# PEER expert-matrix stage: one-hot tiles shared between ScalarE and VectorE over three buffers, and the closing norms of the paired sample blocks moved ahead of the last block

A Trainium2 kernel in raw Bass, reviewed for correctness before it was run.

## The reference

~~~python
import math
import jax, jax.numpy as jnp
from jax import lax
import numpy as np
D_MODEL = 2048
BATCH = 1
SEQ = 128
DEPTH = 1
DEC_BATCH = 1
DEC_SEQ = 512
PAST_LEN = 128
GRID_W = 64
HEAD_DIM = 128
GQA_Q_HEADS = D_MODEL // 256
GQA_KV_HEADS = GQA_Q_HEADS // 4
GQA_GROUP = GQA_Q_HEADS // GQA_KV_HEADS
DIFF_HEADS = D_MODEL // 512
DIFF_V_DIM = 2 * HEAD_DIM
GQA_Q_W = GQA_Q_HEADS * HEAD_DIM
GQA_KV_W = GQA_KV_HEADS * HEAD_DIM
DIFF_QK_W = DIFF_HEADS * 2 * HEAD_DIM
DIFF_V_W = DIFF_HEADS * DIFF_V_DIM
GATE_W = 2 * D_MODEL
PROJ_W = GQA_Q_W + 2 * GQA_KV_W + 2 * DIFF_QK_W + DIFF_V_W + GATE_W
Q_BLOCK = 128
ROPE_THETA = 10000.0
ROPE_PAIRS_PER_AXIS = HEAD_DIM // 4
PEER_HEADS = 8
PEER_N_KEYS = 128
PEER_N_EXPERTS = PEER_N_KEYS * PEER_N_KEYS
PEER_QUERY_DIM = 256
PEER_HALF = PEER_QUERY_DIM // 2
PEER_TOPK = 16
PEER_TOKEN_BLOCK = 128
NORM_EPS = 1e-6
kernel_name = "hybrid_gqa_diffattn_peer_diffusion_step"
def rms_norm(x, g):
    xf = x.astype(jnp.float32)
    y = xf * lax.rsqrt(jnp.mean(xf * xf, axis=-1, keepdims=True) + NORM_EPS)
    return (y * g.astype(jnp.float32)).astype(x.dtype)
def axial_rope_tables(n_tokens):
    rows = n_tokens // GRID_W
    row = jnp.repeat(jnp.arange(rows, dtype=jnp.float32), GRID_W)
    col = jnp.tile(jnp.arange(GRID_W, dtype=jnp.float32), rows)
    inv = ROPE_THETA ** (-jnp.arange(ROPE_PAIRS_PER_AXIS, dtype=jnp.float32) / ROPE_PAIRS_PER_AXIS)
    ar = row[:, None] * inv
    ac = col[:, None] * inv
    ang = jnp.concatenate([ar, ar, ac, ac], axis=-1)
    return jnp.cos(ang), jnp.sin(ang)
def apply_rope(x, cos, sin):
    shape = (1, cos.shape[0]) + (1,) * (x.ndim - 3) + (cos.shape[1],)
    c = cos.reshape(shape).astype(x.dtype)
    s = sin.reshape(shape).astype(x.dtype)
    x1, x2, x3, x4 = jnp.split(x, 4, axis=-1)
    rot = jnp.concatenate([-x2, x1, -x4, x3], axis=-1)
    return x * c + rot * s
def gqa_attention(q, k, v):
    B, Tq = q.shape[:2]
    nb = Tq // Q_BLOCK
    qb = q.reshape(B, nb, Q_BLOCK, GQA_KV_HEADS, GQA_GROUP, HEAD_DIM).transpose(1, 0, 2, 3, 4, 5)
    scale = HEAD_DIM ** -0.5
    def block(qblk):
        s = jnp.einsum('bqhgd,bkhd->bhgqk', qblk, k, preferred_element_type=jnp.float32) * scale
        p = jax.nn.softmax(s, axis=-1).astype(v.dtype)
        return jnp.einsum('bhgqk,bkhd->bqhgd', p, v)
    o = lax.map(block, qb)
    return o.transpose(1, 0, 2, 3, 4, 5).reshape(B, Tq, GQA_Q_W)
def diff_attention(q, k, v, lam):
    B, Tq = q.shape[:2]
    nb = Tq // Q_BLOCK
    qb = q.reshape(B, nb, Q_BLOCK, DIFF_HEADS, 2, HEAD_DIM).transpose(1, 0, 2, 3, 4, 5)
    scale = HEAD_DIM ** -0.5
    def block(qblk):
        s = jnp.einsum('bqhcd,bkhcd->bhcqk', qblk, k, preferred_element_type=jnp.float32) * scale
        p = jax.nn.softmax(s, axis=-1)
        a = (p[:, :, 0] - lam * p[:, :, 1]).astype(v.dtype)
        return jnp.einsum('bhqk,bkhe->bqhe', a, v)
    o = lax.map(block, qb)
    return o.transpose(1, 0, 2, 3, 4).reshape(B, Tq, DIFF_HEADS, DIFF_V_DIM)
def peer_layer(h, w_query, sub_keys, expert_u, expert_v):
    B, T, D = h.shape
    n = B * T
    xt = h.reshape(n, D)
    q = (xt @ w_query).reshape(n, PEER_HEADS, 2, PEER_HALF)
    s = jnp.einsum('nhcd,hckd->nhck', q, sub_keys, preferred_element_type=jnp.float32)
    s1, i1 = lax.top_k(s[:, :, 0], PEER_TOPK)
    s2, i2 = lax.top_k(s[:, :, 1], PEER_TOPK)
    cand_s = (s1[..., :, None] + s2[..., None, :]).reshape(n, PEER_HEADS, PEER_TOPK * PEER_TOPK)
    cand_i = (i1[..., :, None] * PEER_N_KEYS + i2[..., None, :]).reshape(n, PEER_HEADS, PEER_TOPK * PEER_TOPK)
    top_s, pos = lax.top_k(cand_s, PEER_TOPK)
    idx = jnp.take_along_axis(cand_i, pos, axis=-1)
    wts = jax.nn.softmax(top_s, axis=-1)
    nb = n // PEER_TOKEN_BLOCK
    def block(args):
        xb, ib, wb = args
        u = jnp.take(expert_u, ib, axis=0)
        a = jax.nn.gelu(jnp.einsum('nd,nhkd->nhk', xb, u, preferred_element_type=jnp.float32), approximate=False)
        coef = (a * wb).astype(xb.dtype)
        return jnp.einsum('nhk,nhkd->nd', coef, jnp.take(expert_v, ib, axis=0))
    out = lax.map(block, (xt.reshape(nb, PEER_TOKEN_BLOCK, D),
                          idx.reshape(nb, PEER_TOKEN_BLOCK, PEER_HEADS, PEER_TOPK),
                          wts.reshape(nb, PEER_TOKEN_BLOCK, PEER_HEADS, PEER_TOPK)))
    return out.reshape(B, T, D)
def trunk_layer(x, cond, p, layer_idx, rope=None, ctx=None):
    B, T, _ = x.shape
    mod = jax.nn.silu(cond) @ p['w_ada'] + p['b_ada']
    sh1, sc1, g1, sh2, sc2, g2 = [m[:, None, :] for m in jnp.split(mod, 6, axis=-1)]
    h = rms_norm(x, p['norm1_g']) * (1 + sc1) + sh1
    z = h @ p['w_in']
    sizes = (GQA_Q_W, GQA_KV_W, GQA_KV_W, DIFF_QK_W, DIFF_QK_W, DIFF_V_W, GATE_W)
    points = np.cumsum(sizes)[:-1].tolist()
    q_g, k_g, v_g, q_d, k_d, v_d, gate_logits = jnp.split(z, points, axis=-1)
    q_g = rms_norm(q_g.reshape(B, T, GQA_Q_HEADS, HEAD_DIM), p['q_norm_g'])
    k_g = rms_norm(k_g.reshape(B, T, GQA_KV_HEADS, HEAD_DIM), p['k_norm_g'])
    v_g = v_g.reshape(B, T, GQA_KV_HEADS, HEAD_DIM)
    q_d = q_d.reshape(B, T, DIFF_HEADS, 2, HEAD_DIM)
    k_d = k_d.reshape(B, T, DIFF_HEADS, 2, HEAD_DIM)
    v_d = v_d.reshape(B, T, DIFF_HEADS, DIFF_V_DIM)
    own = (k_g, v_g, k_d, v_d)
    if rope is None:
        keys_g, vals_g, keys_d, vals_d = own
    else:
        cos, sin = rope
        q_g = apply_rope(q_g, cos, sin)
        q_d = apply_rope(q_d, cos, sin)
        ck_g, cv_g, ck_d, cv_d = ctx
        keys_g = jnp.concatenate([apply_rope(k_g, cos, sin), ck_g], axis=1)
        vals_g = jnp.concatenate([v_g, cv_g], axis=1)
        keys_d = jnp.concatenate([apply_rope(k_d, cos, sin), ck_d], axis=1)
        vals_d = jnp.concatenate([v_d, cv_d], axis=1)
    o_g = gqa_attention(q_g, keys_g, vals_g)
    lam_init = 0.8 - 0.6 * math.exp(-0.3 * layer_idx)
    lam = (jnp.exp(jnp.sum((p['lq1'] * p['lk1']).astype(jnp.float32)))
           - jnp.exp(jnp.sum((p['lq2'] * p['lk2']).astype(jnp.float32))) + lam_init)
    o_d = diff_attention(q_d, keys_d, vals_d, lam)
    o_d = (rms_norm(o_d, p['subln_g']) * (1 - lam_init)).reshape(B, T, DIFF_V_W)
    gate_a, gate_b = jnp.split(jax.nn.sigmoid(gate_logits), 2, axis=-1)
    merged = gate_a * (o_g @ p['w_branch_a']) + gate_b * (o_d @ p['w_branch_b'])
    x = x + g1 * (merged @ p['w_out'])
    h2 = rms_norm(x, p['norm2_g']) * (1 + sc2) + sh2
    x = x + g2 * peer_layer(h2, p['peer_w_query'], p['peer_sub_keys'], p['peer_u'], p['peer_v'])
    return x, own
def setup_inputs(seed: int = 0) -> dict:
    key = jax.random.key(seed)
    ks = jax.random.split(key, 32)
    f32 = jnp.float32
    D = D_MODEL
    def nrm(k, shape, scale):
        return jax.random.normal(k, shape, f32) * scale
    return {
        'x_prompt': nrm(ks[0], (BATCH, SEQ, D), 1.0),
        'x_sample': nrm(ks[1], (DEC_BATCH, DEC_SEQ, D), 1.0),
        'c': nrm(ks[2], (DEC_BATCH, D), 1.0),
        'cache_gqa_k': nrm(ks[3], (DEC_BATCH, DEPTH, PAST_LEN, GQA_KV_HEADS, HEAD_DIM), 1.0),
        'cache_gqa_v': nrm(ks[4], (DEC_BATCH, DEPTH, PAST_LEN, GQA_KV_HEADS, HEAD_DIM), 1.0),
        'cache_diff_k': nrm(ks[5], (DEC_BATCH, DEPTH, PAST_LEN, DIFF_HEADS, 2, HEAD_DIM), 1.0),
        'cache_diff_v': nrm(ks[6], (DEC_BATCH, DEPTH, PAST_LEN, DIFF_HEADS, DIFF_V_DIM), 1.0),
        'c_ctx': nrm(ks[7], (D,), 1.0),
        'w_ada': nrm(ks[8], (DEPTH, D, 6 * D), 0.5 * D ** -0.5),
        'b_ada': nrm(ks[9], (DEPTH, 6 * D), 0.01),
        'norm1_g': 1.0 + nrm(ks[10], (DEPTH, D), 0.02),
        'norm2_g': 1.0 + nrm(ks[11], (DEPTH, D), 0.02),
        'w_in': nrm(ks[12], (DEPTH, D, PROJ_W), D ** -0.5),
        'q_norm_g': 1.0 + nrm(ks[13], (DEPTH, HEAD_DIM), 0.02),
        'k_norm_g': 1.0 + nrm(ks[14], (DEPTH, HEAD_DIM), 0.02),
        'lambda_q1': nrm(ks[15], (DEPTH, HEAD_DIM), 0.1),
        'lambda_k1': nrm(ks[16], (DEPTH, HEAD_DIM), 0.1),
        'lambda_q2': nrm(ks[17], (DEPTH, HEAD_DIM), 0.1),
        'lambda_k2': nrm(ks[18], (DEPTH, HEAD_DIM), 0.1),
        'diff_subln_g': 1.0 + nrm(ks[19], (DEPTH, DIFF_V_DIM), 0.02),
        'w_branch_a': nrm(ks[20], (DEPTH, GQA_Q_W, D), GQA_Q_W ** -0.5),
        'w_branch_b': nrm(ks[21], (DEPTH, DIFF_V_W, D), DIFF_V_W ** -0.5),
        'w_out': nrm(ks[22], (DEPTH, D, D), D ** -0.5),
        'peer_w_query': nrm(ks[23], (DEPTH, D, PEER_HEADS * PEER_QUERY_DIM), D ** -0.5),
        'peer_sub_keys': nrm(ks[24], (DEPTH, PEER_HEADS, 2, PEER_N_KEYS, PEER_HALF), PEER_HALF ** -0.5),
        'peer_u': nrm(ks[25], (DEPTH, PEER_N_EXPERTS, D), D ** -0.5),
        'peer_v': nrm(ks[26], (DEPTH, PEER_N_EXPERTS, D), PEER_HEADS ** -0.5),
        'final_norm_g': 1.0 + nrm(ks[27], (D,), 0.02),
    }
def reference(x_prompt, x_sample, c, cache_gqa_k, cache_gqa_v, cache_diff_k, cache_diff_v,
              c_ctx, w_ada, b_ada, norm1_g, norm2_g, w_in, q_norm_g, k_norm_g,
              lambda_q1, lambda_k1, lambda_q2, lambda_k2, diff_subln_g,
              w_branch_a, w_branch_b, w_out, peer_w_query, peer_sub_keys, peer_u, peer_v,
              final_norm_g):
    rope = axial_rope_tables(x_sample.shape[1])
    xp = x_prompt
    xs = x_sample
    new_k_g, new_v_g, new_k_d, new_v_d = [], [], [], []
    for l in range(DEPTH):
        p = {
            'w_ada': w_ada[l], 'b_ada': b_ada[l], 'norm1_g': norm1_g[l], 'norm2_g': norm2_g[l],
            'w_in': w_in[l], 'q_norm_g': q_norm_g[l], 'k_norm_g': k_norm_g[l],
            'lq1': lambda_q1[l], 'lk1': lambda_k1[l], 'lq2': lambda_q2[l], 'lk2': lambda_k2[l],
            'subln_g': diff_subln_g[l], 'w_branch_a': w_branch_a[l], 'w_branch_b': w_branch_b[l],
            'w_out': w_out[l], 'peer_w_query': peer_w_query[l], 'peer_sub_keys': peer_sub_keys[l],
            'peer_u': peer_u[l], 'peer_v': peer_v[l],
        }
        xp, (k_g, v_g, k_d, v_d) = trunk_layer(xp, c_ctx[None, :], p, l)
        new_k_g.append(k_g)
        new_v_g.append(v_g)
        new_k_d.append(k_d)
        new_v_d.append(v_d)
        ctx = (cache_gqa_k[:, l], cache_gqa_v[:, l], cache_diff_k[:, l], cache_diff_v[:, l])
        xs, _ = trunk_layer(xs, c, p, l, rope=rope, ctx=ctx)
    y_prompt = rms_norm(xp, final_norm_g)
    y_sample = rms_norm(xs, final_norm_g)
    new_gqa_k = jnp.stack(new_k_g, axis=1)
    new_gqa_v = jnp.stack(new_v_g, axis=1)
    new_diff_k = jnp.stack(new_k_d, axis=1)
    new_diff_v = jnp.stack(new_v_d, axis=1)
    return (y_prompt, y_sample, new_gqa_k, new_gqa_v, new_diff_k, new_diff_v)
_drawn_inputs = setup_inputs
def setup_inputs(seed=0):
    import zlib
    import numpy as np
    out = dict(_drawn_inputs(seed))
    spreads = {}
    factors = {'cache_gqa_k': 8.0,
     'cache_gqa_v': 8.0,
     'b_ada': 4.183,
     'norm1_g': 2.928,
     'norm2_g': 6.502,
     'q_norm_g': 8.0,
     'k_norm_g': 2.854,
     'lambda_q1': 5.671,
     'lambda_k1': 6.016,
     'lambda_q2': 5.544,
     'lambda_k2': 4.753,
     'diff_subln_g': 8.0,
     'final_norm_g': 7.875,
     'cache_diff_k': 8.0,
     'cache_diff_v': 8.0}
    for name, (base, spread) in spreads.items():
        noise = np.random.default_rng([zlib.crc32(name.encode()), seed]).standard_normal(out[name].shape)
        drawn = base * np.exp(spread * noise) if base else spread * noise
        out[name] = __import__('jax').numpy.asarray(drawn.astype(out[name].dtype))
    for name, factor in factors.items():
        out[name] = (out[name] * factor).astype(out[name].dtype)
    return out
~~~

## The kernel before

This version passed the check below.

Parts that the change does not touch are left out, as marked.

~~~python
import math
from contextlib import ExitStack, contextmanager
import numpy as np
import concourse.bass as bass
from concourse import mybir
D = 2048
SEQ = 128
DEC_SEQ = 512
PAST = 128
GRID_W = 64
HD = 128
QH, KVH, DH = 8, 2, 4
VD = 2 * HD
P = 128
KT = D // P
NB = (SEQ + DEC_SEQ) // P
SB = DEC_SEQ // P
CH = 512
PROJ_W = QH * HD + 2 * KVH * HD + 2 * DH * 2 * HD + DH * VD + 2 * D
QG0, KG0, VG0 = 0, QH * HD, (QH + KVH) * HD
QD0 = (QH + 2 * KVH) * HD
KD0 = QD0 + 2 * DH * HD
VD0 = KD0 + 2 * DH * HD
ZW = VD0 + DH * VD
NKH = KVH + 2 * DH
VW = KVH * HD + DH * VD
ADA_CH, QKV_CH, DCH = 6 * D // CH, ZW // CH, D // CH
ADA_W = 2 * CH
ADA_PR = 6 * D // ADA_W
ADA_FIRST = 18
DEPTH = (2, 4, 4)
GROUP = (1, 1, SB - 1)
ATT_BLOCKS = (1, SB)
WS = 3
HALF = KT // 2 * CH
QKV_HALVES, GROUP_HALVES = 2 * QKV_CH, 10 * DCH
H_QKV = (2 * ADA_CH, 2 * ADA_CH + QKV_HALVES + GROUP_HALVES)
EARLY_HALVES = 4
H_BR = (H_QKV[0] + QKV_HALVES, H_QKV[1] + QKV_HALVES - EARLY_HALVES, H_QKV[1] + QKV_HALVES + GROUP_HALVES - EARLY_HALVES)
H_OUT = tuple(h + 6 * DCH for h in H_BR)
H_QRY = tuple(h + 2 * DCH for h in H_OUT)
# ... lines 42 to 62 left out
RING_AT = first_order()
A_QKV, A_ATT = ADA_FIRST, ADA_FIRST + QKV_CH
A_BR = A_ATT + 6
A_OUT = A_BR + 2 * DCH
A_QRY = A_OUT + DCH
U_QKV = (0, QKV_CH + 6 * DCH)
U_BR = (QKV_CH, U_QKV[1] + SB * QKV_CH, U_QKV[1] + SB * QKV_CH + 6 * DCH)
U_OUT = tuple(u + 4 * DCH * g for u, g in zip(U_BR, GROUP))
U_QRY = tuple(u + DCH * g for u, g in zip(U_OUT, GROUP))
T_O = (NB, NB + 3, NB + 6)
T_M = tuple(t + g for t, g in zip(T_O, GROUP))
T_H = tuple(t + g for t, g in zip(T_M, GROUP))
EPS = 1e-6
SCALE = HD ** -0.5
LAM_INIT = 0.8 - 0.6 * math.exp(-0.3 * 0)
NEG = -3.0e38
PH, NK, TOPK = 8, 128, 16
STEPS = NB * PH
RING = 4
LAST = GROUP[2]
UR = 10
LR = RING + 3
PAIR = 2
STEPS_U = PAIR * PH
QUAD = 4
HOTS = P // QUAD
U_EARLY = WS * HALF // D
NQ = 4
EARLY = 13
VR_0 = 6
DOTS_FIRST = 10
# ... lines 94 to 114 left out
def build(nc, I, O):
    f32, u32 = mybir.dt.float32, mybir.dt.uint32
    ALU, ACT, AX = mybir.AluOpType, mybir.ActivationFunctionType, mybir.AxisListType
    ds = bass.ds
    mod = nc.dram_tensor("mod_rows", (2, 6 * D), f32).ap()
    zs = nc.dram_tensor("z_blocks", (NB, P, ZW), f32).ap()
    osd = nc.dram_tensor("o_blocks", (NB, P, D), f32).ap()
    x1d = nc.dram_tensor("x1_blocks", (NB, P, D), f32).ap()
    vsd = nc.dram_tensor("v_sums", (P, D), f32).ap()
    scd = nc.dram_tensor("scores", (P, STEPS * VD), f32).ap()
# ... lines 125 to 146 left out
    with ctx:
        def sb(name, shape, dt=f32):
            return ctx.enter_context(nc.sbuf_tensor(name, shape, dt))
        def sem(name):
            return ctx.enter_context(nc.semaphore(name))
# ... lines 152 to 163 left out
        ps = ctx.enter_context(nc.psum_tensor("ps", [P, 8 * 512], f32))
# ... lines 165 to 169 left out
        def bg(lo, n):
            return big[:, lo:lo + n]
        def zn(lo, n):
            return zone[:, lo:lo + n]
        def bank(b, n=512):
            return ps[:, b * 512:b * 512 + n]
        def wk(lo, n):
# ... lines 177 to 194 left out
        KTB, PTBS = A1, (A1 + NKH * P, A1 + 6400)
        merged = [zn(CH * i, CH) for i in (1, 2, 3, 5)]
        KBS, QBS = (G0 + 4 * D + 256, W0 + HALF), (G0 + 4 * D + 256, W0 + HALF + 2 * VW)
# ... lines 198 to 201 left out
        QZ, QT = A1, A1 + NB * CH + 2 * CH
# ... lines 203 to 216 left out
        LATE_AT = (2 * PH - 2) * 2 * TOPK
# ... lines 218 to 222 left out
        early_raw = [bg(G0 + CH * j, CH) for j in range(2)]
        o_nat = (ac(A1 + 3 * D, D), zn(D, D), zn(0, D))
        def stay(c, lb):
            if c == DCH - 1:
                return zn(lb * CH, CH)
            places = [ac(A1 + 3 * D + CH * j, CH) for j in range(4)] + [zn(3 * CH, CH), zn(7 * CH, CH), zt[:, 3], zt[:, 4], qts[:, :]]
            return places[c * LAST + lb]
        def u_slot(i):
            return bg((i % UR) * D, D)
        pair_small = (zt_f[:, 4 * CH:5 * CH], qts[:, :])
        pair_ids = [t[:, 0:2 * P].rearrange("p (c n) -> p c n", c=2) for t in pair_small]
        pair_dots, pair_wts = [t[:, 2 * P:3 * P] for t in pair_small], [t[:, 3 * P:4 * P] for t in pair_small]
        turned_3 = (zt_f[:, 0:3 * P], zt_f[:, 4 * CH:4 * CH + 3 * P])
        def hot(n):
            return zn(n % 2 * CH * 2, CH * 2).rearrange("p (t c e) -> p t c e", t=QUAD, c=2)
        def coef_slot(b, q):
            first = (ac(0, D), ac(D, D), ac(2 * D, D), ac(3 * D, D), ac(A1, D), ac(A1 + 3 * D, D), acc, hcur)
            return bg(q * D, D) if b else first[q]
        def coef_tile(b, i):
            return coef_slot(b, i // TOPK)[:, i % TOPK * P:(i % TOPK + 1) * P]
        def coef_runs(b):
            return ((bg(0, PH * D), 0, P),) if b else ((ac(0, 5 * D), 0, 80), (ac(A1 + 3 * D, D), 80, 96), (bg(10 * D, 2 * D), 96, P))
        def row_slot(i):
            return (misc[:, :], zt_f[:, 0:D], zn(0, D))[i % 3]
        R3_SLOTS = (bg(8 * D, D), bg(9 * D, D), zn(D, D), coef_slot(0, 0), coef_slot(1, 0), coef_slot(0, 1), coef_slot(1, 1))
        R3 = 2 * TOPK * PH
        r3_turns = [i % 3 if i < 64 else (i - 64) % 5 if i < 124 else (i - 124) % 7 for i in range(R3)]
        acc_3, h_3 = ac(A1 + D, D), ac(A1 + 2 * D, D)
        x1_end, gate_end, gain_end = (coef_slot(0, 2), coef_slot(0, 3), coef_slot(0, 4)), coef_slot(1, 2), coef_slot(1, 3)
        y_end = (coef_slot(0, 5), coef_slot(1, 4))
        END_AT = 100
        def r3_fills(i):
# ... lines 255 to 260 left out
        def v_slot_0(n):
            return (slot(0), slot(1), slot(2), slot(3), hcur, bg(WS * HALF - D, D))[n % VR_0]
        idx_0, wts_0, dots_0, coef_0, coef_t0, idx_f0 = [zn(3328 + P * i, P) for i in range(6)]
        idx_t0 = idx_f0.bitcast(u32)
        spread_0 = [bg(G0 + 4 * D + 1024 * i, 1024) for i in range(2)]
# ... lines 266 to 291 left out
               for s in range(2)]
        each = dict(br=sem("g_br_ready"), g1=sem("g_g1"), ou=sem("g_ou_ready"), ou_st=[sem(f"g_ou_st{i}") for i in range(4)],
                    tq=sem("g_tq"), te=sem("g_te"), sk=sem("g_sk"), se=sem("g_se"), sc_st=[sem(f"g_sc_st{i}") for i in range(4)])
        grp = [dict(grp[s], again=again, before=before, **each) for s, again, before in ((0, 0, 0), (0, 1, 1), (1, 0, 2))]
        early_in = [sem(f"early_in{j}") for j in range(3)]
        ring_free = sem("ring_free")
        u_in, v_in = [sem(f"u_in{i}") for i in range(UR)], [sem(f"v_in{i}") for i in range(VR_0)]
        ring_in = [sem(f"ring_in{i}") for i in range(RING)]
        u_free = sem("u_free")
        hot_ok, built, c_ok = sem("hot_ok"), sem("built"), sem("c_ok")
        row_in, row_done = [sem(f"row_in{i}") for i in range(3)], sem("row_done")
        r3_free = sem("r3_free")
        late_in = ring_in + v_in[:LR - RING]
        r3_in = ring_in + v_in[LR - RING:]
        idx_ok, idx_tr, idx_t_ok = sem("idx_ok"), sem("idx_tr"), sem("idx_t_ok")
        coef_ok, coef_tr, spread_ok = sem("coef_ok"), sem("coef_tr"), sem("spread_ok")
        coef_t_ok = sem("coef_t_ok")
        sum_ok, sum_st = sem("sum_ok"), sem("sum_st")
        vq_free = sem("vq_free")
        sc_in, sel_ready, tk_neg, tk_exp, ge_done = sem("sc_in"), sem("sel_ready"), sem("tk_neg"), sem("tk_exp"), sem("ge_done")
        fa_in = sem("fa_in")
        f_ms, f_rs, y_ready, y_out, kv_out = sem("f_ms"), sem("f_rs"), sem("y_ready"), sem("y_out"), sem("kv_out")
        block = ctx.enter_context(nc.Block())
        def block_of(g, lb):
            return (SB, 0, 1 + lb)[g]
        Z0 = (0, QKV_CH)
        NORMED = 3
        ZTS = (2, 2, 3)
        def zo(p, c, lb):
            return zn(lb * CH, CH) if p and c >= QKV_CH - 2 else ac(QZ + lb * CH, CH)
        def ada_bank(p):
            return 2 if p >= 4 else (0, 2, 4, 0)[p]
        def score_at(p, sc):
            return (sc % 2) * (1024 if p else 512)
        KBUF = 4
        ORDER = ((SB,), (1, 2, 3, 0))
        QBANKS = ((4, 5, 6, 7), (4, 5, 6, 2))
# ... lines 329 to 340 left out
        def choice_behind(m):
            return m // TOPK + 1 if m % TOPK == 4 and m // TOPK + 1 < PH else None
        TOKENS_AT = (3, 5, 7, 9, 11, 13, 15, 17, 19, 21, 22, 24, 25, 27, 28, 30, 32)
        def tokens_behind(b, sc):
            first = EARLY + 32 * b
            lo, hi = (0, TOKENS_AT[0]) if sc is None else TOKENS_AT[sc:sc + 2]
            return range(min(first + lo, P), min(first + hi, P))
        STEPS_3 = LAST * PH
        def hots_behind(t, k):
            if PH < t <= PH + 4:
                return [(0, (t - PH - 1) * 8 + k - 8)] if k >= 8 else []
            if t == STEPS_U:
                return [(1, n) for n in range(3 * k - 3, 3 * k) if 0 <= n < HOTS]
            return []
        def done_output(sc):
            return sc if sc < 8 else 8 + (sc - 9) // 2 if sc % 2 else None
        @block.sync
        def _(sp):
            final_row = I["final_norm_g"].rearrange("(a n) -> a n", a=1).to_broadcast([P, D])
            def half(n, i, step, ap):
                sp.wait_ge(w_free, n + 1 + i * step)
                sp.nop(nofuse=True)
                sp.dma_start(w[:, n % WS], ap).then_inc(w_in_sem[n % WS], 16)
            def part(t, h, at):
# ... lines 365 to 442 left out
            def attention(p):
                a = att[p]
                T, blocks = (SB + 1, SB) if p else (1, 1)
                QB = QBS[p]
# ... lines 447 to 495 left out
            for g in range(3):
# ... lines 497 to 507 left out
                if g == 1:
                    sp.wait_ge(sum_st, 16 * NQ * NQ)
                    sp.wait_ge(mm_done, U_BR[1] + 2)
                    sp.dma_start(acc, vsd).then_inc(fa_in, 16)
                    sp.dma_start(ac(A1 + 2 * D, D), x1d[SB]).then_inc(fa_in, 16)
                    sp.dma_start(skn.rearrange("p (c d) -> p c d", c=2 * PH), sub).then_inc(sk_in, 16)
                if g == 2:
# ... lines 515 to 548 left out
                if g == 1:
                    sp.wait_ge(mm_done, U_OUT[1])
                    sp.dma_start(ac(A1, D), final_row).then_inc(fa_in, 16)
                    sp.wait_ge(sk_t, 8)
                    ada_rows(ADA_PR)
                    sp.dma_start(ac(A1 + 3 * D, D), mod[1:2, 5 * D:6 * D].to_broadcast([P, D])).then_inc(fa_in, 16)
                sp.wait_ge(t_done, 4 * (T_M[g] + n))
                def norm2_rows():
# ... lines 557 to 559 left out
                if g == 0:
                    ada_rows(6)
                sp.dma_start(zn(0, D), mod[cnd:cnd + 1, 2 * D:3 * D].to_broadcast([P, D])).then_inc(G["g1"], 16)
                if g < 2:
                    sp.dma_start(zn(D, D), xs[0] if g else xp[0]).then_inc(G["xt"][0], 16)
                else:
                    sp.dma_start(gain, I["norm2_g"].to_broadcast([P, D])).then_inc(s["row"], 16)
                for c in range(DCH):
# ... lines 568 to 581 left out
                    if g < 2 and c == 1:
                        sp.wait_ge(mm_done, U_OUT[g])
                        sp.wait_ge(sk_t, 4 * (g + 1))
                        if g == 1:
                            sp.wait_ge(y_ready, 1)
                            sp.dma_start(yp[0], ac(A1 + 2 * D, D)).then_inc(y_out, 16)
                        else:
# ... lines 589 to 593 left out
                for c in range(DCH):
# ... lines 595 to 599 left out
                    if g == 1 and c == 1:
                        sp.wait_ge(s["h"], 4 * (R + 1))
                        sp.wait_ge(att[1]["st"], 16 * LAST)
                        for lb in range(2):
                            sp.dma_start(o_nat[lb], osd[block_of(2, lb)]).then_inc(grp[2]["nat"][lb], 16)
# ... lines 605 to 614 left out
                    for v in range(first, last):
                        sp.wait_ge(G["se"], B * DCH + v + 1)
                        at = (STEP0[g] + PH * (v % n) + 2 * (v // n)) * VD
                        sp.dma_start(scd[:, at:at + CH], zn((v % 4) * CH, CH)).then_inc(G["sc_st"][v % 4], 16)
            sp.wait_ge(ring_free, RING + 2 * PH * 2 * TOPK)
            sp.dma_start(fin_x, x1d[0]).then_inc(fa_in, 16)
            sp.dma_start(fin_gate, mod[0:1, 5 * D:6 * D].to_broadcast([P, D])).then_inc(fa_in, 16)
            sp.dma_start(fin_gain, final_row).then_inc(fa_in, 16)
            sp.wait_ge(y_ready, 2)
            sp.dma_start(ys[0], fin_x).then_inc(y_out, 16)
            for i in range(4):
                sp.wait_ge(grp[2]["sc_st"][i], 16 * (GROUP[2] + grp[2]["before"]))
            for i in range(P):
                if i < 3:
                    (lambda: None, lambda: sp.wait_ge(c_ok, HOTS), lambda: sp.wait_ge(built, PAIR * HOTS))[i]()
                else:
                    sp.wait_ge(row_done, i - 2)
                sp.dma_start(row_slot(i), ev[i * NK:(i + 1) * NK, :]).then_inc(row_in[i % 3], 16)
                if i == END_AT:
                    for lb in range(LAST):
                        sp.dma_start(x1_end[lb], x1d[1 + lb]).then_inc(fa_in, 16)
                    sp.dma_start(gate_end, mod[0:1, 5 * D:6 * D].to_broadcast([P, D])).then_inc(fa_in, 16)
                    sp.dma_start(gain_end, final_row).then_inc(fa_in, 16)
            for n, (lb, y) in enumerate(((2, x1_end[2]), (0, y_end[0]), (1, y_end[1]))):
                sp.wait_ge(y_ready, 3 + n)
                sp.dma_start(ys[1 + lb], y).then_inc(y_out, 16)
            sp.wait_ge(y_out, 16 * (2 + LAST))
        @block.gpsimd
        def _(pool):
            pool.dma_start(small[:, 0:16], I["c"].rearrange("a (p t) -> (a p) t", p=P)).then_inc(cond_in, 16)
            pool.dma_start(small[:, 16:32], I["c_ctx"].rearrange("(p t) -> p t", p=P)).then_inc(cond_in, 16)
            def bias(p):
                pool.dma_start(ada_st[p % 2], I["b_ada"][:, p * ADA_W:(p + 1) * ADA_W].to_broadcast([2, ADA_W])).then_inc(bias_in[p % 2], 16)
            bias(0)
            bias(1)
            for n, v in enumerate(("lambda_q1", "lambda_k1", "lambda_q2", "lambda_k2")):
                pool.dma_start(misc[:, n * HD:(n + 1) * HD], I[v].to_broadcast([P, HD])).then_inc(rows_in, 16)
            nc.gpsimd.memset(ident[:, :], 0.0).then_inc(mats, 1)
            pool.wait_ge(mats, 1)
            nc.gpsimd.affine_select(out=ident[:, :], in_=ident[:, :], compare_op=ALU.not_equal, fill=1.0, base=0,
                                    pattern=[[-1, P]], channel_multiplier=1).then_inc(mats, 1)
            nc.gpsimd.iota(iota16[:, :], pattern=[[1, TOPK]], base=0, channel_multiplier=0,
                           allow_small_or_imprecise_dtypes=True).then_inc(mats, 1)
            nc.gpsimd.iota(iota128[:, :], pattern=[[1, P]], base=0, channel_multiplier=0,
                           allow_small_or_imprecise_dtypes=True).then_inc(mats, 1)
            for p in range(ADA_PR):
                pool.wait_ge(ada_sum, p + 1)
# ... lines 662 to 734 left out
            for t in range(PH):
# ... lines 736 to 739 left out
                for k in range(2 * TOPK):
# ... lines 741 to 744 left out
                    elif turn < 2:
                        pool.wait_ge(u_free, UR + PAIR * P - 8 + turn + 1)
                    elif turn > 2:
                        pool.wait_ge(row_done, TOPK * (1 + (turn - 3) // 2))
                    pool.indirect_dma_start(R3_SLOTS[turn], None, eu if k < TOPK else ev,
                                            bass.IndirectOffsetOnAxis(ap=sel[:, t % 2, k % TOPK:k % TOPK + 1], axis=0)).then_inc(r3_in[turn], 16)
            pool.wait_ge(kv_out, 16 * 4)
        @block.tensor
        def _(pe):
# ... lines 754 to 804 left out
            def norm1_turn(b):
                pe.wait_ge(nrm[3]["h"], b + 1)
                transposes(b, nbuf[3][1])
            pe.wait_ge(mats, 3)
            norm1_turn(0)
            pe.wait_ge(t_free, 4 + 4)
# ... lines 811 to 823 left out
            def attention(p):
                a = att[p]
                T, blocks = (SB + 1, SB) if p else (1, 1)
                QB = QBS[p]
# ... lines 828 to 843 left out
                if p:
                    pe.wait_ge(idx_ok, 1)
                    nc.tensor.transpose(bank(7, P), idx_0, ident[:, :]).then_inc(idx_tr, 1)
                for t in range(T):
                    pe.wait_ge(a["kn"][t % KBUF], 32 * (t // KBUF + 1))
# ... lines 849 to 855 left out
                if p:
                    pe.wait_ge(idx_t_ok, 1)
                    pe.wait_ge(coef_ok, 1)
                    nc.tensor.transpose(bank(7, P), coef_0, ident[:, :]).then_inc(coef_tr, 1)
                    for n in range(EARLY):
                        token(n)
# ... lines 862 to 957 left out
            for g in range(3):
# ... lines 959 to 977 left out
                def branch(c, first, i, early=False):
# ... lines 979 to 984 left out
                    for p_ in range(2):
# ... lines 986 to 988 left out
                        for b in range(n):
                            v = (2 + p_) * n + b
                            pe.wait_ge(bank_free, u + (v + 1 + NB - DEPTH[g]))
                            products(oT[g][:, p_ * (KT // 2):(p_ + 1) * (KT // 2)], b, nh, bk(v), True, True).then_inc(mm_done, 1)
                        if not turned:
                            release(u + (3 + p_) * n)
# ... lines 995 to 1097 left out
            def build_coefs(b):
                pe.wait_ge(coef_ok, 2 + b)
                if b:
                    pe.wait_ge(coef_t_ok, 1 + b)
                for j, src in enumerate((pair_dots[b], pair_ids[b][:, 0], pair_ids[b][:, 1])):
                    ins = nc.tensor.transpose(bank(0)[:, j * P:(j + 1) * P], src, ident[:, :])
                ins.then_inc(coef_tr, 1)
                for n in range(HOTS):
                    g = b * HOTS + n
                    pe.wait_ge(hot_ok, g + 1)
                    if g >= 7:
                        pe.wait_ge(c_ok, g - 6)
                    for t in range(QUAD):
                        ins = nc.tensor.matmul(bank(1 + g % 7)[:, t * P:(t + 1) * P], hot(g)[:, t, 1], hot(g)[:, t, 0], start=True, stop=True)
                    ins.then_inc(built, 1)
            pe.wait_ge(mats, 4)
            for b in range(PAIR):
                build_coefs(b)
            pe.wait_ge(c_ok, PAIR * HOTS)
            for i in range(P):
                pe.wait_ge(row_in[i % 3], 16 * (i // 3 + 1))
                for b in range(PAIR):
                    for c in range(NQ):
                        ins = nc.tensor.matmul(bank(NQ * b + c), coef_tile(b, i), row_slot(i)[:, c * CH:(c + 1) * CH],
                                               start=(i == 0), stop=(i == P - 1))
                ins.then_inc(row_done, 1)
        @block.scalar
        def _(sa):
            def evac(u, bk, to, func=ACT.Copy):
                sa.wait_ge(mm_done, u + 1)
                nc.scalar.activation(to, bank(bk), func).then_inc(bank_free, 1)
            def transposed(B, b, dst):
                for q in range(4):
                    sa.wait_ge(t_done, B * 4 + q + 1)
                    nc.scalar.activation(dst[:, 4 * q:4 * q + 4, b * P:(b + 1) * P],
                                         bank(4 + q).rearrange("p (k n) -> p k n", k=4), ACT.Copy).then_inc(t_free, 1)
            def root(s, b):
                sa.wait_ge(nrm_ms, s["base"] + b + 1)
                nc.scalar.activation(small[:, 1:2], small[:, 0:1], ACT.Sqrt).then_inc(nrm_rs, 1)
            def top_exps(step):
                sa.wait_ge(tk_neg, step + 1)
                nc.scalar.activation(ex16, top, ACT.Exp, bias=ntop, accum_out=exsum).then_inc(tk_exp, 1)
            def gelus(g, at):
                sa.wait_ge(ring_free, at + RING + TOPK)
# ... lines 1142 to 1154 left out
            def qkv(p):
# ... lines 1156 to 1160 left out
                for c in range(QKV_CH):
                    for lb in range(n):
# ... lines 1163 to 1166 left out
                        if c < NORMED:
# ... lines 1168 to 1173 left out
                            sa.wait_ge(bank_free, U_QKV[p] + x + NB + 1)
                            nc.scalar.activation(head_roots(x, nh), head_ms(x, 0, nh), ACT.Sqrt, bias=eps_col).then_inc(qn_rs, 1)
                        if p:
                            for m in dots_behind(x):
# ... lines 1178 to 1184 left out
            def spread_quarter(q):
                if q >= 2:
                    sa.wait_ge(ring_free, RING + P + 32 * (q - 1))
                nc.scalar.activation(spread_0[q % 2][:, 0:1024:33], coef_t0[:, 32 * q:32 * q + 32], ACT.Copy).then_inc(spread_ok, 1)
            def attention(p):
                a = att[p]
                T, blocks = (SB + 1, SB) if p else (1, 1)
                kT = ac(KTB, NKH * T * P).rearrange("p (h n) -> p h n", h=NKH)
                for t in range(T):
                    for g, n in enumerate((4, 4, 2)):
                        sa.wait_ge(a["kt"], 3 * t + g + 1)
                        nc.scalar.activation(kT[:, 4 * g:4 * g + n, t * P:(t + 1) * P],
                                             bank(4 + g, n * P).rearrange("p (h n) -> p h n", h=n), ACT.Copy).then_inc(a["ke"], 1)
                    if p and t == 3:
                        sa.wait_ge(ring_free, RING + P)
                        nc.scalar.activation(coef_0, dots_0, ACT.Gelu).then_inc(ge_done, 1)
                if p:
                    sa.wait_ge(coef_tr, 1)
                    nc.scalar.activation(coef_t0, bank(7, P), ACT.Copy).then_inc(coef_t_ok, 1)
                    sa.wait_ge(coef_t_ok, 1)
                    spread_quarter(0)
                    spread_quarter(1)
# ... lines 1207 to 1210 left out
                for i in range(blocks):
# ... lines 1212 to 1224 left out
                    for g in range(4):
                        sa.wait_ge(a["qt"], qb * 4 + g + 1)
                        nc.scalar.activation(misc[:, g * 512:(g + 1) * 512], bank(QBANKS[p][g]), ACT.Copy).then_inc(a["qe"], 1)
                    if i:
                        diff_root(qb - 1)
                    exps(0)
                    exps(1)
                    for sc in range(16):
                        o = done_output(sc)
                        if o is not None:
                            sa.wait_ge(a["pt"], qb * 12 + 12 + o + 1)
                            sa.wait_ge(a["pv"], qb * 12 + o + 1)
                            nc.scalar.activation(ac(PTBS[p] + (o % 2) * 640, T * P), ps[:, 2048:2048 + T * P], ACT.Copy).then_inc(a["pe"], 1)
                        if sc + 2 < 16:
                            exps(sc + 2)
# ... lines 1240 to 1250 left out
            for g in range(3):
# ... lines 1252 to 1285 left out
                for i in range(4 if g < 2 else 0):
                    sa.wait_ge(sk_t, 4 * g + i + 1)
                    nc.scalar.activation(misc[:, i * 512:(i + 1) * 512], bank(4 + i), ACT.Copy).then_inc(sk_e, 1)
                for lb in range(n):
                    transposed(T_M[g] + lb, lb, mT[g])
# ... lines 1291 to 1321 left out
                def turned(v):
                    sa.wait_ge(G["tq"], B * DCH + v + 1)
                    if v:
                        sa.wait_ge(G["sk"], B * DCH + v)
                    nc.scalar.activation(qts[:, :], bank(5), ACT.Copy).then_inc(G["te"], 1)
                def scored(x):
                    sa.wait_ge(G["sk"], B * DCH + x + 1)
                    if x >= 4:
                        sa.wait_ge(G["sc_st"][x % 4], 16 * (B + x // 4))
                    nc.scalar.activation(zn((x % 4) * CH, CH), bank(6), ACT.Copy).then_inc(G["se"], 1)
                for v in range(units + 1 if n == 1 else units + 2):
                    if n == 1:
# ... lines 1334 to 1348 left out
                    if g == 2 and v in (5, units + 1):
                        gelus(1, (PH + 6 + v // units) * 2 * TOPK)
                if g < 2:
                    top_exps(STEP0[g])
            def pair_gelu(b):
                sa.wait_ge(u_free, UR + (b + 1) * P)
                nc.scalar.activation(pair_dots[b], pair_dots[b], ACT.Gelu).then_inc(ge_done, 1)
                sa.wait_ge(coef_tr, 2 + b)
                nc.scalar.activation(turned_3[b], bank(0, 3 * P), ACT.Copy).then_inc(coef_t_ok, 1)
            def coefs_out(b, n):
                g = b * HOTS + n
                sa.wait_ge(built, g + 1)
                src = bank(1 + g % 7).rearrange("p (t e) -> p e t", t=QUAD)
                for run, lo, hi in coef_runs(b):
                    dst = run.rearrange("p (e t) -> p e t", t=P)[:, :, n * QUAD:(n + 1) * QUAD]
                    ins = nc.scalar.activation(dst, src[:, lo:hi], ACT.Copy)
                ins.then_inc(c_ok, 1)
            for t in range(STEPS_U):
                top_exps(2 * PH + t + 1)
                if t == 1:
                    final_root(2)
                if t == PH:
                    pair_gelu(0)
                    sa.wait_ge(y_out, 32)
                for k in range(TOPK):
                    for b, n in hots_behind(t, k):
                        coefs_out(b, n)
            pair_gelu(1)
            for n in range(HOTS):
                coefs_out(1, n)
            for t in range(PH):
                if 0 < t < PH - 1:
                    top_exps(2 * PH + STEPS_U + t + 1)
                sa.wait_ge(r3_free, t * 2 * TOPK + TOPK)
                nc.scalar.activation(gel, dots, ACT.Gelu).then_inc(ge_done, 1)
                if t == 0:
                    top_exps(2 * PH + STEPS_U + 1)
            for n in range(LAST):
                final_root(3 + n)
        @block.vector
        def _(dve):
            ch = Chain(dve, dve_s)
            link = ch.link
            V = nc.vector
# ... lines 1393 to 1529 left out
            def peer_step(g, step, q, m, ahead=None, during=None, late=None):
# ... lines 1531 to 1551 left out
                for k in range(TOPK):
# ... lines 1553 to 1555 left out
                    if during:
                        during(TOPK + k)
            def final(x1, gate, gain, nth, rows=acc):
                link(V.tensor_tensor(rows, rows, gate, ALU.mult))
                normed_rows(rows, x1, gain, nth, x1)
            def normed_rows(rows, x1, gain, nth, to):
                link(V.tensor_tensor(rows, rows, x1, ALU.add))
                link(V.tensor_tensor_reduce(out=x1, in0=rows, in1=rows, scale=1.0, scalar=0.0, op0=ALU.mult, op1=ALU.add,
# ... lines 1564 to 1569 left out
            def qkv(p):
# ... lines 1571 to 1583 left out
                for c in range(QKV_CH):
                    for lb in range(n):
# ... lines 1586 to 1588 left out
                        if p and c * n + lb == QKV_CH * SB - 1:
                            dve.wait_ge(idx_tr, 1)
                            V.tensor_copy(idx_t0, bank(7, P)).then_inc(idx_t_ok, 1)
                        if p:
                            dots_run(c * n + lb)
# ... lines 1594 to 1620 left out
            def attention(p):
# ... lines 1622 to 1625 left out
                for b in range(blocks):
# ... lines 1627 to 1647 left out
                    def out(o, qb=qb):
# ... lines 1649 to 1655 left out
                        c0, n = (o * HD, HD) if o < 8 else (QH * HD + (o - 8) * VD, VD)
                        V.tensor_scalar(onat[:, c0:c0 + n], bank(out_bank(p, o), n), inv(o if o < 8 else 2 * o - 8), None, ALU.mult).then_inc(a["oe"], 1)
                    def end(qb):
                        dve.wait_ge(a["oe"], qb * 12 + 14)
# ... lines 1660 to 1703 left out
            for g in range(3):
# ... lines 1705 to 1767 left out
                if g < 2:
# ... lines 1769 to 1772 left out
                    if g:
                        dve.wait_ge(fa_in, 64)
                        final(ac(A1 + 2 * D, D), ac(A1 + 3 * D, D), ac(A1, D), 1)
                else:
# ... lines 1777 to 1799 left out
                else:
# ... lines 1801 to 1808 left out
                    for j in range(2):
                        peer_step(1, PH + 4 + j, j, PH + 4 + j, choosing(PH + 5 + j, 1 - j), lambda k: item(j, k))
                    peer_step(1, PH + 6, 0, PH + 6, choosing(PH + 7, 1), late=0)
                    peer_step(1, PH + 7, 1, PH + 7, choose_ahead(0), late=1)
            def pair_coefs(b):
                dve.wait_ge(ge_done, PH + 2 + b)
                V.tensor_tensor(pair_dots[b], pair_dots[b], pair_wts[b], ALU.mult).then_inc(coef_ok, 1)
            def hots(b, n):
                g, turned = b * HOTS + n, turned_3[b]
                if n == 0:
                    dve.wait_ge(coef_t_ok, 2 + b)
                if g >= 2:
                    dve.wait_ge(built, g - 1)
                x = hot(g)
                V.tensor_tensor(x[:, :, 1], iota128[:, :].unsqueeze(1).to_broadcast([P, QUAD, P]),
                                turned[:, 2 * P + n * QUAD:2 * P + (n + 1) * QUAD].unsqueeze(2).to_broadcast([P, QUAD, P]), ALU.is_equal)
                for t in range(QUAD):
                    at = n * QUAD + t
                    ins = V.tensor_scalar(x[:, t, 0], iota128[:, :], turned[:, P + at:P + at + 1], turned[:, at:at + 1], ALU.is_equal, ALU.mult)
                ins.then_inc(hot_ok, 1)
            dve.wait_ge(mats, 4)
            dve.sem_inc(u_free, UR - U_EARLY)
            for t in range(STEPS_U):
                b, h = t // PH, t % PH
                ahead = choose_ahead(t + 1)
                for k in range(TOPK):
                    if k == 11 and t == 1:
                        dve.wait_ge(fa_in, 112)
                        final(fin_x, fin_gate, fin_gain, 2)
                    for _ in range(4 if k < 10 else 64):
                        next(ahead, None)
                    m = t * TOPK + k
                    x = u_slot(m)
                    dve.wait_ge(u_in[m % UR], 16 * (m // UR + 1))
                    V.tensor_tensor_reduce(out=x, in0=x, in1=h_of[b], scale=1.0, scalar=0.0, op0=ALU.mult, op1=ALU.add,
                                           accum_out=pair_dots[b][:, h * TOPK + k:h * TOPK + k + 1]).then_inc(u_free, 1)
                    if t == PH and k == 10:
                        pair_coefs(0)
                    for pair, n in hots_behind(t, k):
                        hots(pair, n)
            def arrived_3(i):
                dve.wait_ge(r3_in[r3_turns[i]], 16 * r3_fills(i))
                return R3_SLOTS[r3_turns[i]]
            def step_3(t):
                ahead = choose_ahead(STEPS_U + t + 1) if t + 1 < PH else iter(())
                for k in range(TOPK):
                    for _ in range(4 if t else 0):
                        next(ahead, None)
                    x = arrived_3(t * 2 * TOPK + k)
                    V.tensor_tensor_reduce(out=x, in0=x, in1=h_3, scale=1.0, scalar=0.0, op0=ALU.mult, op1=ALU.add,
                                           accum_out=dots[:, k:k + 1]).then_inc(r3_free, 1)
                    if t == 0:
                        if k == 0:
                            pair_coefs(1)
                        for pair, n in hots_behind(STEPS_U, k):
                            hots(pair, n)
                if t == 0:
                    dve.wait_ge(u_free, UR + PAIR * P)
                    link(V.memset(acc_3, 0.0))
                dve.wait_ge(ge_done, PH + 2 + PAIR + t)
                link(V.tensor_tensor(coef, gel, wts[:, t % 2 * 16:t % 2 * 16 + 16], ALU.mult))
                for k in range(TOPK):
                    for _ in range(0 if t else 4):
                        next(ahead, None)
                    i = t * 2 * TOPK + TOPK + k
                    signal(V.scalar_tensor_tensor(acc_3, arrived_3(i), coef[:, k:k + 1], acc_3, ALU.mult, ALU.add), r3_free, i + 1)
            for t in range(PH):
                step_3(t)
            dve.wait_ge(fa_in, 112 + 16 * (LAST + 2))
            final(x1_end[2], gate_end, gain_end, 3, acc_3)
            dve.wait_ge(row_done, P)
            for lb in range(PAIR):
                for c in range(NQ):
                    ins = V.tensor_tensor(y_end[lb][:, c * CH:(c + 1) * CH], bank(NQ * lb + c), gate_end[:, c * CH:(c + 1) * CH], ALU.mult)
                link(ins)
                normed_rows(y_end[lb], x1_end[lb], gain_end, 4 + lb, y_end[lb])
_INS = ["x_prompt", "x_sample", "c", "cache_gqa_k", "cache_gqa_v", "cache_diff_k", "cache_diff_v", "c_ctx", "w_ada", "b_ada",
        "norm1_g", "norm2_g", "w_in", "q_norm_g", "k_norm_g", "lambda_q1", "lambda_k1", "lambda_q2", "lambda_k2",
        "diff_subln_g", "w_branch_a", "w_branch_b", "w_out", "peer_w_query", "peer_sub_keys", "peer_u", "peer_v",
        "final_norm_g"]
_OUTS = [(1, SEQ, D), (1, DEC_SEQ, D), (1, 1, SEQ, KVH, HD), (1, 1, SEQ, KVH, HD), (1, 1, SEQ, DH, 2, HD), (1, 1, SEQ, DH, VD)]
def rope_tables():
    f = np.float32
    rows = DEC_SEQ // GRID_W
    row = np.repeat(np.arange(rows, dtype=f), GRID_W)
    col = np.tile(np.arange(GRID_W, dtype=f), rows)
# ... lines 1895 to 1900 left out
def kernel(**inputs):
# ... lines 1902 to 1906 left out
    for name, a in [(n, np.ascontiguousarray(inputs[n])) for n in _INS] + [("rope_cos", cos), ("rope_sin", sin)]:
        arrays[f"in_{name}"] = a
        I[name] = nc.dram_tensor(f"in_{name}", a.shape, mybir.dt.from_np(a.dtype), kind="ExternalInput").ap()
    O = [nc.dram_tensor(f"out_{i}", s, mybir.dt.float32, kind="ExternalOutput").ap() for i, s in enumerate(_OUTS)]
# ... lines 1911 to 1914 left out
~~~

## The change

The change takes one-hot construction off VectorE, which is busy with expert dot products. ScalarE now builds every one-hot tile of the first paired block and every third tile of the second, computing `relu(1 - 2*(iota - id)^2)` and then scaling one half by the coefficient. A third one-hot buffer in `zt_f` gives the two producers and TensorE more slack. The final norms of the two paired blocks move into the last step of the third block, so the first one's output DMA can overlap the remaining accumulation.

~~~diff
--- before.py
+++ after.py
@@ -233,9 +233,15 @@
         pair_ids = [t[:, 0:2 * P].rearrange("p (c n) -> p c n", c=2) for t in pair_small]
         pair_dots, pair_wts = [t[:, 2 * P:3 * P] for t in pair_small], [t[:, 3 * P:4 * P] for t in pair_small]
         turned_3 = (zt_f[:, 0:3 * P], zt_f[:, 4 * CH:4 * CH + 3 * P])
         def hot(n):
-            return zn(n % 2 * CH * 2, CH * 2).rearrange("p (t c e) -> p t c e", t=QUAD, c=2)
+            at = (zn(0, 2 * CH), zn(2 * CH, 2 * CH), zt_f[:, CH:3 * CH])[n % 3]
+            return at.rearrange("p (t c e) -> p t c e", t=QUAD, c=2)
+        def by_scalar(b, n):
+            return b == 0 or n % 3 == 2
+        def hots_by(b, n, scalar):
+            return sum(by_scalar(x // HOTS, x % HOTS) == scalar for x in range(b * HOTS + n + 1))
+        minus_ids = zt_f[:, 3 * CH:3 * CH + 2 * P]
         def coef_slot(b, q):
             first = (ac(0, D), ac(D, D), ac(2 * D, D), ac(3 * D, D), ac(A1, D), ac(A1 + 3 * D, D), acc, hcur)
             return bg(q * D, D) if b else first[q]
         def coef_tile(b, i):
@@ -297,9 +303,10 @@
         ring_free = sem("ring_free")
         u_in, v_in = [sem(f"u_in{i}") for i in range(UR)], [sem(f"v_in{i}") for i in range(VR_0)]
         ring_in = [sem(f"ring_in{i}") for i in range(RING)]
         u_free = sem("u_free")
-        hot_ok, built, c_ok = sem("hot_ok"), sem("built"), sem("c_ok")
+        hot_ok, hot_a, built, c_ok = sem("hot_ok"), sem("hot_a"), sem("built"), sem("c_ok")
+        hot_part = sem("hot_part")
         row_in, row_done = [sem(f"row_in{i}") for i in range(3)], sem("row_done")
         r3_free = sem("r3_free")
         late_in = ring_in + v_in[:LR - RING]
         r3_in = ring_in + v_in[LR - RING:]
@@ -346,12 +353,12 @@
             lo, hi = (0, TOKENS_AT[0]) if sc is None else TOKENS_AT[sc:sc + 2]
             return range(min(first + lo, P), min(first + hi, P))
         STEPS_3 = LAST * PH
         def hots_behind(t, k):
-            if PH < t <= PH + 4:
-                return [(0, (t - PH - 1) * 8 + k - 8)] if k >= 8 else []
+            if PH < t < STEPS_U:
+                return [n for n in range(5 * (t - PH - 1), 5 * (t - PH)) if k == 0 and n < HOTS]
             if t == STEPS_U:
-                return [(1, n) for n in range(3 * k - 3, 3 * k) if 0 <= n < HOTS]
+                return [n for n in range(3 * k - 3, 3 * k) if 0 <= n < HOTS]
             return []
         def done_output(sc):
             return sc if sc < 8 else 8 + (sc - 9) // 2 if sc % 2 else None
         @block.sync
@@ -625,19 +632,19 @@
             for i in range(4):
                 sp.wait_ge(grp[2]["sc_st"][i], 16 * (GROUP[2] + grp[2]["before"]))
             for i in range(P):
                 if i < 3:
-                    (lambda: None, lambda: sp.wait_ge(c_ok, HOTS), lambda: sp.wait_ge(built, PAIR * HOTS))[i]()
+                    (lambda: None, lambda: sp.wait_ge(built, PAIR * HOTS), lambda: sp.wait_ge(built, PAIR * HOTS))[i]()
                 else:
                     sp.wait_ge(row_done, i - 2)
                 sp.dma_start(row_slot(i), ev[i * NK:(i + 1) * NK, :]).then_inc(row_in[i % 3], 16)
                 if i == END_AT:
                     for lb in range(LAST):
                         sp.dma_start(x1_end[lb], x1d[1 + lb]).then_inc(fa_in, 16)
                     sp.dma_start(gate_end, mod[0:1, 5 * D:6 * D].to_broadcast([P, D])).then_inc(fa_in, 16)
                     sp.dma_start(gain_end, final_row).then_inc(fa_in, 16)
-            for n, (lb, y) in enumerate(((2, x1_end[2]), (0, y_end[0]), (1, y_end[1]))):
-                sp.wait_ge(y_ready, 3 + n)
+            for lb, y in enumerate((y_end[0], y_end[1], x1_end[2])):
+                sp.wait_ge(y_ready, 3 + lb)
                 sp.dma_start(ys[1 + lb], y).then_inc(y_out, 16)
             sp.wait_ge(y_out, 16 * (2 + LAST))
         @block.gpsimd
         def _(pool):
@@ -1103,9 +1110,9 @@
                     ins = nc.tensor.transpose(bank(0)[:, j * P:(j + 1) * P], src, ident[:, :])
                 ins.then_inc(coef_tr, 1)
                 for n in range(HOTS):
                     g = b * HOTS + n
-                    pe.wait_ge(hot_ok, g + 1)
+                    pe.wait_ge(hot_a if by_scalar(b, n) else hot_ok, hots_by(b, n, by_scalar(b, n)))
                     if g >= 7:
                         pe.wait_ge(c_ok, g - 6)
                     for t in range(QUAD):
                         ins = nc.tensor.matmul(bank(1 + g % 7)[:, t * P:(t + 1) * P], hot(g)[:, t, 1], hot(g)[:, t, 0], start=True, stop=True)
@@ -1354,8 +1361,28 @@
                 sa.wait_ge(u_free, UR + (b + 1) * P)
                 nc.scalar.activation(pair_dots[b], pair_dots[b], ACT.Gelu).then_inc(ge_done, 1)
                 sa.wait_ge(coef_tr, 2 + b)
                 nc.scalar.activation(turned_3[b], bank(0, 3 * P), ACT.Copy).then_inc(coef_t_ok, 1)
+                nc.scalar.activation(minus_ids, bank(0, 3 * P)[:, P:3 * P], ACT.Copy, scale=-1.0).then_inc(hot_part, 1)
+            def hots_scalar(b, n):
+                g, x = b * HOTS + n, hot(b * HOTS + n)
+                parts = b + 1 + 2 * hots_by(b, n, True)
+                if g >= 3:
+                    sa.wait_ge(built, g - 2)
+                sa.wait_ge(hot_part, parts - 2)
+                sa.wait_ge(coef_t_ok, 2 + b)
+                for t in range(QUAD):
+                    for c in range(2):
+                        at = c * P + n * QUAD + t
+                        ins = nc.scalar.activation(x[:, t, c], iota128[:, :], ACT.Square, bias=minus_ids[:, at:at + 1])
+                ins.then_inc(hot_part, 1)
+                sa.wait_ge(hot_part, parts - 1)
+                nc.scalar.activation(x, x, ACT.Relu, bias=iota128[:, 1:2], scale=-2.0).then_inc(hot_part, 1)
+                sa.wait_ge(hot_part, parts)
+                for t in range(QUAD):
+                    at = n * QUAD + t
+                    ins = nc.scalar.activation(x[:, t, 0], x[:, t, 0], ACT.Copy, scale=turned_3[b][:, at:at + 1])
+                ins.then_inc(hot_a, 1)
             def coefs_out(b, n):
                 g = b * HOTS + n
                 sa.wait_ge(built, g + 1)
                 src = bank(1 + g % 7).rearrange("p (t e) -> p e t", t=QUAD)
@@ -1369,14 +1396,21 @@
                     final_root(2)
                 if t == PH:
                     pair_gelu(0)
                     sa.wait_ge(y_out, 32)
-                for k in range(TOPK):
-                    for b, n in hots_behind(t, k):
-                        coefs_out(b, n)
+                    sa.wait_ge(mats, 4)
+                for n in hots_behind(t, 0):
+                    hots_scalar(0, n)
+                    if n:
+                        coefs_out(0, n - 1)
+                    if n == HOTS - 1:
+                        coefs_out(0, n)
             pair_gelu(1)
-            for n in range(HOTS):
-                coefs_out(1, n)
+            for n in range(HOTS + 2):
+                if n < HOTS and by_scalar(1, n):
+                    hots_scalar(1, n)
+                if n >= 2:
+                    coefs_out(1, n - 2)
             for t in range(PH):
                 if 0 < t < PH - 1:
                     top_exps(2 * PH + STEPS_U + t + 1)
                 sa.wait_ge(r3_free, t * 2 * TOPK + TOPK)
@@ -1816,10 +1850,9 @@
             def hots(b, n):
                 g, turned = b * HOTS + n, turned_3[b]
                 if n == 0:
                     dve.wait_ge(coef_t_ok, 2 + b)
-                if g >= 2:
-                    dve.wait_ge(built, g - 1)
+                dve.wait_ge(built, g - 2)
                 x = hot(g)
                 V.tensor_tensor(x[:, :, 1], iota128[:, :].unsqueeze(1).to_broadcast([P, QUAD, P]),
                                 turned[:, 2 * P + n * QUAD:2 * P + (n + 1) * QUAD].unsqueeze(2).to_broadcast([P, QUAD, P]), ALU.is_equal)
                 for t in range(QUAD):
@@ -1843,10 +1876,8 @@
                     V.tensor_tensor_reduce(out=x, in0=x, in1=h_of[b], scale=1.0, scalar=0.0, op0=ALU.mult, op1=ALU.add,
                                            accum_out=pair_dots[b][:, h * TOPK + k:h * TOPK + k + 1]).then_inc(u_free, 1)
                     if t == PH and k == 10:
                         pair_coefs(0)
-                    for pair, n in hots_behind(t, k):
-                        hots(pair, n)
             def arrived_3(i):
                 dve.wait_ge(r3_in[r3_turns[i]], 16 * r3_fills(i))
                 return R3_SLOTS[r3_turns[i]]
             def step_3(t):
@@ -1859,10 +1890,11 @@
                                            accum_out=dots[:, k:k + 1]).then_inc(r3_free, 1)
                     if t == 0:
                         if k == 0:
                             pair_coefs(1)
-                        for pair, n in hots_behind(STEPS_U, k):
-                            hots(pair, n)
+                        for n in hots_behind(STEPS_U, k):
+                            if not by_scalar(1, n):
+                                hots(1, n)
                 if t == 0:
                     dve.wait_ge(u_free, UR + PAIR * P)
                     link(V.memset(acc_3, 0.0))
                 dve.wait_ge(ge_done, PH + 2 + PAIR + t)
@@ -1871,18 +1903,20 @@
                     for _ in range(0 if t else 4):
                         next(ahead, None)
                     i = t * 2 * TOPK + TOPK + k
                     signal(V.scalar_tensor_tensor(acc_3, arrived_3(i), coef[:, k:k + 1], acc_3, ALU.mult, ALU.add), r3_free, i + 1)
-            for t in range(PH):
-                step_3(t)
-            dve.wait_ge(fa_in, 112 + 16 * (LAST + 2))
-            final(x1_end[2], gate_end, gain_end, 3, acc_3)
-            dve.wait_ge(row_done, P)
-            for lb in range(PAIR):
+                    if t == PH - 1 and k in (8, 15):
+                        pair_final(k // 15)
+            def pair_final(lb):
+                dve.wait_ge(fa_in, 112 + 16 * (LAST + 2))
+                dve.wait_ge(row_done, P)
                 for c in range(NQ):
                     ins = V.tensor_tensor(y_end[lb][:, c * CH:(c + 1) * CH], bank(NQ * lb + c), gate_end[:, c * CH:(c + 1) * CH], ALU.mult)
                 link(ins)
-                normed_rows(y_end[lb], x1_end[lb], gain_end, 4 + lb, y_end[lb])
+                normed_rows(y_end[lb], x1_end[lb], gain_end, 3 + lb, y_end[lb])
+            for t in range(PH):
+                step_3(t)
+            final(x1_end[2], gate_end, gain_end, 5, acc_3)
 _INS = ["x_prompt", "x_sample", "c", "cache_gqa_k", "cache_gqa_v", "cache_diff_k", "cache_diff_v", "c_ctx", "w_ada", "b_ada",
         "norm1_g", "norm2_g", "w_in", "q_norm_g", "k_norm_g", "lambda_q1", "lambda_k1", "lambda_q2", "lambda_k2",
         "diff_subln_g", "w_branch_a", "w_branch_b", "w_out", "peer_w_query", "peer_sub_keys", "peer_u", "peer_v",
         "final_norm_g"]
~~~

## The check

The check is the build for the chip, then a run in the instruction-level simulator with its race detector on. The run must end, and the outputs must be finite and agree with the reference within bounds. The ways it can end:

A. it passes
B. a data race: two accesses to the same memory (SBUF, PSUM or DRAM) that nothing orders, a PSUM bank conflict among them
C. a semaphore race: a wait that different increments can meet, or an increment or clear that is not ordered with a wait and can change what the wait sees
D. deadlock or hang: instructions wait on each other for ever, whether the build finds the cycle, the simulator stops, or the run times out
E. NaN or inf turns up in an output or on the way
F. wrong values: finite, but they differ from the reference by more than the check allows
G. a read of memory that was never written or still holds another tile's data, or an access out of bounds
H. the build refuses the kernel: no space, an operand or instruction that the hardware rules do not allow, or a check of the builder such as low-precision accumulation
I. the chip stops the program with an error

## The review, before the run

**One-hot arithmetic.** `minus_ids` is a scaled copy of bank 0 columns P:3P, so its column `c*P + n*QUAD + t` holds minus the id that VectorE reads at `turned[:, P+at]` (c=0) or `turned[:, 2*P+...]` (c=1). `Square` gives d². `Relu` with `scale=-2.0` and bias `iota128[:, 1:2]`, which is 1.0, gives 1 at d=0 and 0 for any |d| ≥ 1. Ids lie in 0..127, so all values are exact. The last `Copy` scales only `x[:, t, 0]`, as VectorE does. `mats >= 4` is waited before ScalarE reads `iota128`.

**`hot_part` counts.** Each `pair_gelu` adds 1 and each scalar tile adds 2.
- For (0,0), `parts` is 1+2=3. The waits are 1, 2, 3, and the counts reach them in that order.
- For (1,2), `hots_by` is 33 and `parts` is 68. The first wait is 66 = 64 + 2.
- All increments come from ScalarE, so no foreign increment can meet a wait.

**`hot_a` and `hot_ok`.** Each has one producer. TensorE waits `hot_a` 1..32 for block 0. For block 1 it waits `hot_ok` 1, 2, then `hot_a` 33, and so on. VectorE still executes n=0 of block 1, so its `coef_t_ok` wait remains.

**Three hot slots.** Both producers wait `built >= g-2`, which means tile g-3 in the same slot has been consumed. This also orders writes when the producer changes.

**Space in `zt_f`.** `turned_3[0]` is 0:384, the third slot 512:1536, `minus_ids` 1536:1792, and `turned_3[1]` 2048:2432. They are disjoint. The old kernel already loaded `row_slot(1)` over `zt_f[:, 0:D]` while selection was still running, so the selection scratch cannot be there. Rows 1 and 2 now both wait `built >= PAIR * HOTS`, which follows the last read of `minus_ids` and `turned_3[0]` through `hot_a`.

**PSUM bank 0.** The `minus_ids` read comes after the `coef_t_ok` increment, so that semaphore alone would not protect it. TensorE's next bank 0 transpose follows 32 `hot_a` waits, each behind the `hot_part` wait. The row matmuls follow `c_ok` 64, behind `hot_part >= 66`. Banks 1..7 keep the `c_ok >= g-6` guard.

**Deadlock, block 0.** Steps 9..15 give 5·7=35 places for 32 tiles. `coefs_out(0, n-1)` follows `hots_scalar(0, n)`, and tile 31 is drained at the end. In `hots_scalar` and `coefs_out` the only other engine that ScalarE waits on is TensorE, and for these tiles TensorE waits only on ScalarE tiles and `coefs_out` copies already issued.

**Deadlock, block 1.** `coefs_out(1, n-2)` trails. `hots_scalar(1, 5)` needs `built` 35, which is tile (1,2), already produced. VectorE's `hots(1, 6)` needs 36, which needs (1,2) from ScalarE and (1,3) from itself at k=2. TensorE tile 39 needs `c_ok` 33, which is `coefs_out(1, 0)`. There is no cycle.

**Final norms.** The `nth` order is now 3, 4, 5, matching `final_root(3 + n)`; ScalarE reaches these after its last Gelu, which VectorE has already waited for. `y_ready` 3, 4, 5 match `y_end[0]`, `y_end[1]`, `x1_end[2]` and `ys[1 + lb]`. `pair_final` waits `fa_in` 192 and `row_done` 128. The row loop does not depend on VectorE's last step. `y_end`, `x1_end`, `gate_end` and `gain_end` do not overlap `R3_SLOTS` or `acc_3`. `pair_final` is defined before `step_3` is called.

**Least trust.** ScalarE now makes the first hot writes to `zone` and `zt_f`, after score stores out of `zone` whose waits are not shown. It follows `u_free`, `coef_tr` and the `tk_neg` of step 9, so it trails VectorE at nearly the point where VectorE used to write the same `zone` bytes. The per-partition `scale` on `Copy` is an ordinary ScalarE operand: the Trainium skill's page on ScalarE activation LUTs allows [128,1] pointers for scale and bias.

Chances: A 86%, B 6%, C 1%, D 2%, E 1%, F 2%, G 1%, H 1%, I 0%.
Forecast: A.

## The result

The version passed the check. It also gave the right result on a Trainium2 chip.

## Why

The version passed, and the printed lines account for most of the risky places. Each slip below is reasoned from the code and was not run.

**Three hot slots.** Tile g lives in slot `n % 3` of `hot(g)`. Before a rewrite, ScalarE has `if g >= 3: sa.wait_ge(built, g - 2)` and VectorE has `dve.wait_ge(built, g - 2)`. Both say that tile g-3, the slot's last user, has been multiplied. In block 1 ScalarE takes n % 3 == 2, so g % 3 is always 1, and VectorE keeps slots 2 and 0. A slot changes producer only at the start of block 1: g=32 and g=33 wait for `built` 30 and 31, which cover tiles 29 and 30. In VectorE's `hots`, from g=35 on, a wait of g-3 would leave tile g-3 unproven.

**`hot_part`.** `parts = b + 1 + 2 * hots_by(b, n, True)` counts one `minus_ids` copy per pair and two increments per scalar tile. For (1,2) it gives 2 + 66 = 68, so the first wait is for 66. Block 0 ends at 1 + 64 = 65. Without the `b`, the first wait would be for 65, already met before the second `minus_ids` copy had finished, and `Square` could read block 0's ids.

**TensorE's waits.** `hots_by` gives each producer its own count: `hot_a` 1 to 32 in block 0, then `hot_ok` 1, `hot_ok` 2 and `hot_a` 33. Each semaphore has one producing engine, so no other increment can meet the wait.

**Number of tiles.** ScalarE visits `hots_behind(t, 0)` for t = 9 to 15, five tiles each, 35 places for 32 tiles. Four per step would give 28, and TensorE would wait for `hot_a` 29 while ScalarE, further on in `pair_gelu(1)`, waited for a transpose that comes after TensorE's block 0.

**Memory taken over.** The third slot is `zt_f` 512:1536 and `minus_ids` is 1536:1792; both lie inside `row_slot(1)`, which is `zt_f[:, 0:D]`. The old row 1 wait, `c_ok` at `HOTS`, would have let that load land during block 1. The new wait, `built` at `PAIR * HOTS`, comes after every hot tile has been read.

**PSUM.** ScalarE reads bank 0 a second time, for `minus_ids`, after it has raised `coef_t_ok`. TensorE's next write there comes after 32 `hot_a` waits (block 1's transposes) or after `c_ok` 64 (the row products). Each lies behind a `hot_part` count that includes the copy. Banks 1 to 7 keep `pe.wait_ge(c_ok, g - 6)`.

**Numbers.** At the matching id, `Square` gives 0 and `Relu` gives the bias, which is 1. Elsewhere d² is at least 1, so the argument is at most about -1 and `Relu` gives 0. An error of a few units in the last place in d² cannot change that.

**Final norms.** The order 3, 4, 5 agrees in VectorE's calls, ScalarE's `final_root(3 + n)` and the output loop `(y_end[0], y_end[1], x1_end[2])`. Before `pair_final(0)`, VectorE has passed the `ge_done` wait of the last step, so ScalarE's next work is `final_root(3)`. `row_done` at `P` rests on rows and matmuls that wait for nothing from that step.

**Not settled.** The lines that order the last score stores out of `zone` before ScalarE's first hot write are not printed. Nor are the definitions of `Chain`, `link` and `signal`, which have to order `pair_final` inside the `acc_3` loop. The passing run, with the race detector on, and the right result on the chip are evidence there.

## On a chip

A simulator pass leaves open whether the chip has the right activation table active: the Trainium skill's page on ScalarE activation LUTs says that a function missing from the active set gives wrong values without a fault, and that the compiler normally prevents this by placing the load. The chip run gave the right result, so it did not go wrong there; one run does not prove the order of engines for every timing.

## The review in hindsight

The review forecast A, and that was right. The deciding steps were the counts: `hot_part` worked out at (0,0) and (1,2), the two producers' semaphores taken apart, and the block 1 chain followed through tiles 34, 35, 37, 38 and 39. It also saw that the new `built` wait on row 1 covers the taken-over part of `zt_f` (row 2 already had that wait), and that `coef_t_ok` alone would not protect the second read of bank 0.

One step was thinner than it read. "The old kernel already loaded `row_slot(1)` over `zt_f[:, 0:D]` while selection was still running, so the selection scratch cannot be there" rests on a load that waited for all 32 tiles of block 0, several steps later than the new writes. It speaks for scratch that is used alike in every step, not for data that was still live at steps 8 and 9. `stay` names `zt[:, 3]` as a place for earlier results, probably the bytes of `minus_ids`, and the review did not mention it. The `u_free` wait in `pair_gelu(0)` puts VectorE's first 128 dots before the new write, which is the stronger argument.

The place named as least trusted, the score stores out of `zone`, held.

## What to carry to other kernels

When work on a shared buffer is split between two producers, give each its own semaphore and compute each consumer's wait from the number of tiles that producer has made so far. When a counter also takes one-off increments, such as a setup copy per block, work out the wait at the first tile of the second block, where a missing term is already satisfied by old counts. When a buffer takes over memory that a later load will overwrite, check that the load now waits for the new last reader.
